# A change to a kernel

A Trainium2 kernel in Tile. Each change is traced through the code before it is run; then its result is given, and at the end why.

## The inputs

From the reference program:

~~~python
D_MODEL = 1024
BATCH = 1
SEQ = 512
DEPTH = 2
DA_HEADS = 4
DA_QK_DIM = 64
DA_V_DIM = 2 * DA_QK_DIM
DA_QK_WIDTH = DA_HEADS * 2 * DA_QK_DIM
DA_WIDTH = DA_HEADS * DA_V_DIM
ROPE_THETA = 500000.0
ROT_DIM = DA_QK_DIM // 4
Q_BLOCK = 128
HG_HEADS = 4
HG_K_DIM = 128
HG_V_DIM = 128
HG_K_WIDTH = HG_HEADS * HG_K_DIM
HG_V_WIDTH = HG_HEADS * HG_V_DIM
HG_CHUNK = 64
FFN_HIDDEN = -(-8 * D_MODEL // (3 * 256)) * 256
NORM_EPS = 1e-6
IN_SIZES = (DA_QK_WIDTH, DA_QK_WIDTH, DA_WIDTH,
            HG_K_WIDTH, HG_K_WIDTH, HG_K_WIDTH, HG_V_WIDTH, HG_V_WIDTH,
            D_MODEL, D_MODEL)
IN_WIDTH = sum(IN_SIZES)
kernel_name = "hybrid_diffattn_hgrn2_gated_encoder"
_drawn_inputs = setup_inputs
def setup_inputs(seed: int = 0) -> dict:
    key = jax.random.key(seed)
    ks = jax.random.split(key, 18)
    nrm = jax.random.normal
    f32 = jnp.float32
    x = nrm(ks[0], (BATCH, SEQ, D_MODEL), f32)
    offset = jax.random.randint(ks[1], (BATCH, 1), 0, 1024, dtype=jnp.int32)
    positions = offset + jnp.arange(SEQ, dtype=jnp.int32)[None, :]
    w_in = nrm(ks[2], (DEPTH, D_MODEL, IN_WIDTH), f32) * D_MODEL ** -0.5
    da_lambda = nrm(ks[3], (DEPTH, 4, DA_QK_DIM), f32) * 0.1
    da_norm = 1.0 + 0.02 * nrm(ks[4], (DEPTH, DA_WIDTH), f32)
    hg_lb_logits = 0.5 * nrm(ks[5], (2, DEPTH, HG_K_WIDTH), f32)
    hg_norm = 1.0 + 0.02 * nrm(ks[6], (DEPTH, HG_V_WIDTH), f32)
    w_a = nrm(ks[7], (DEPTH, DA_WIDTH, D_MODEL), f32) * DA_WIDTH ** -0.5
    w_b = nrm(ks[8], (DEPTH, HG_V_WIDTH, D_MODEL), f32) * HG_V_WIDTH ** -0.5
    w_o = nrm(ks[9], (DEPTH, D_MODEL, D_MODEL), f32) * D_MODEL ** -0.5
    attn_norm = 1.0 + 0.02 * nrm(ks[10], (DEPTH, D_MODEL), f32)
    ffn_norm = 1.0 + 0.02 * nrm(ks[11], (DEPTH, D_MODEL), f32)
    w_gate = nrm(ks[12], (DEPTH, D_MODEL, FFN_HIDDEN), f32) * D_MODEL ** -0.5
    w_up = nrm(ks[13], (DEPTH, D_MODEL, FFN_HIDDEN), f32) * D_MODEL ** -0.5
    w_down = nrm(ks[14], (DEPTH, FFN_HIDDEN, D_MODEL), f32) * FFN_HIDDEN ** -0.5
    final_norm = 1.0 + 0.02 * nrm(ks[15], (D_MODEL,), f32)
    return {"x": x, "positions": positions, "w_in": w_in, "da_lambda": da_lambda,
            "da_norm": da_norm, "hg_lb_logits": hg_lb_logits, "hg_norm": hg_norm,
            "w_a": w_a, "w_b": w_b, "w_o": w_o, "attn_norm": attn_norm,
            "ffn_norm": ffn_norm, "w_gate": w_gate, "w_up": w_up, "w_down": w_down,
            "final_norm": final_norm}
def setup_inputs(seed=0):
    import zlib
    import numpy as np
    out = dict(_drawn_inputs(seed))
    spreads = {}
    factors = {'da_norm': 4.741, 'hg_norm': 6.614, 'ffn_norm': 2.972, 'final_norm': 2.865}
    for name, (base, spread) in spreads.items():
        noise = np.random.default_rng([zlib.crc32(name.encode()), seed]).standard_normal(out[name].shape)
        drawn = base * np.exp(spread * noise) if base else spread * noise
        out[name] = __import__('jax').numpy.asarray(drawn.astype(out[name].dtype))
    for name, factor in factors.items():
        out[name] = (out[name] * factor).astype(out[name].dtype)
    return out
~~~

## The kernel

This version passes the check below.

~~~python
import math
from contextlib import ExitStack
import concourse.bass as bass
import concourse.tile as tile
from concourse import mybir
from concourse.masks import make_identity
from concourse._compat import with_exitstack
F32 = mybir.dt.float32
F32R = mybir.dt.float32r
I32 = mybir.dt.int32
I8 = mybir.dt.int8
AF = mybir.ActivationFunctionType
ALU = mybir.AluOpType
AX = mybir.AxisListType
PSUM = bass.MemoryType.PSUM
P = 128
D = 1024
DC = D // P
T = 512
TC = T // P
LAYERS = 2
HEADS = 4
FFN = 2816
FC = FFN // P
EPS = 1e-6
THETA = 500000.0
ROT = 16
FAC = 4
A_Q, A_K, A_V, B_Q, B_FF, B_FB, B_I, B_G, G_A, G_B = (
    0, 512, 1024, 1536, 2048, 2560, 3072, 3584, 4096, 5120)
V_ATT, V_FFN, V_DA, V_HG, V_LB = 0, 16, 32, 40, 48
def _bits(x, n):
    m, e = math.frexp(x)
    return math.ldexp(math.floor(m * (1 << n)), e - n)
@with_exitstack
def kernel_body(
    ctx: ExitStack,
    tc: tile.TileContext,
    x: bass.AP,
    small: bass.AP,
    positions: bass.AP,
    w_in: bass.AP,
    da_lambda: bass.AP,
    w_a: bass.AP,
    w_b: bass.AP,
    w_o: bass.AP,
    w_gate: bass.AP,
    w_up: bass.AP,
    w_down: bass.AP,
    final_norm: bass.AP,
    out: bass.AP,
):
    nc = tc.nc
    PE, DVE, ACT, POOL = nc.tensor, nc.vector, nc.scalar, nc.gpsimd
    load = nc.sync.dma_start
    urgent = tc.high_priority
    def act(o, i, func, bias=None, scale=None, accum=None):
        kw = {}
        if bias is not None:
            kw["bias"] = bias
        if scale is not None:
            kw["scale"] = scale
        if accum is not None:
            kw["accum_out"] = accum
        return ACT.activation(o, i, func, **kw)
    def tt(o, a, b, op):
        return DVE.tensor_tensor(o, a, b, op)
    def stt(o, a, s, b, op0, op1):
        return DVE.scalar_tensor_tensor(o, a, s, b, op0, op1)
    def tsc(o, a, s1, s2, op0, op1=None):
        if op1 is None:
            return DVE.tensor_scalar(o, a, s1, None, op0)
        return DVE.tensor_scalar(o, a, s1, s2, op0, op1)
    def split_act(src, hi, lo):
        return ACT.copy(hi, src), tt(lo, src, hi.bitcast(F32), ALU.subtract)
    def behind(ins, other):
        tc.add_manual_dep(ins.ins, other.ins.name,
                          mybir.DependencyInfo(mybir.DependencyClass.NoSync, mybir.DependencyReason.DATA),
                          reason="keep the tensor engine from waiting")
    cp = ctx.enter_context(tc.tile_pool(name="const", bufs=1))
    wp = ctx.enter_context(tc.tile_pool(name="wraw", bufs=2))
    hp = ctx.enter_context(tc.tile_pool(name="wsplit", bufs=3))
    pm = ctx.enter_context(tc.tile_pool(name="pmain", bufs=4, space=PSUM))
    pside = ctx.enter_context(tc.tile_pool(name="pside", bufs=4, space=PSUM))
    sm = ctx.enter_context(tc.tile_pool(name="small", bufs=2))
    def bank(name="s"):
        return pside.tile([P, T], F32, tag="s", name=name)
    def mbank(name="m"):
        return pm.tile([P, T], F32, tag="m", name=name)
    ident = cp.tile([P, P], F32, name="ident")
    make_identity(nc, ident)
    ones = cp.tile([P, P], F32, name="ones")
    DVE.memset(ones, 1.0)
    ones_r = cp.tile([P, P], F32R, name="ones_r")
    DVE.tensor_copy(ones_r, ones)
    eps = cp.tile([P, 1], F32, name="eps")
    DVE.memset(eps, EPS)
    one = cp.tile([P, 1], F32, name="one")
    DVE.memset(one, 1.0)
    seg = cp.tile([P, 8 * 65], F32, name="seg")
    DVE.memset(seg, 1.0)
    DVE.memset(seg.rearrange("p (b c) -> p b c", c=65)[:, :, 0:1], 0.0)
    masks = cp.tile([P, 5, P], I8, name="masks")
    vecs = cp.tile([P, 64], F32, name="vecs")
    cos = cp.tile([P, TC, 8], F32, name="cos")
    sin = cp.tile([P, TC, 8], F32, name="sin")
    dcoef = cp.tile([P, LAYERS, 2], F32, name="dcoef")
    lbt = cp.tile([P, 8], F32, name="lbt")
    ln1m = cp.tile([P, 8], F32, name="ln1m")
    dgain = cp.tile([P, 8], F32, name="dgain")
    xT = cp.tile([P, DC, T], F32, name="xT")
    hh = cp.tile([P, DC, T], F32R, tag="hh", name="hh")
    hl = cp.tile([P, DC, T], F32R, tag="hl", name="hl")
    rbc = cp.tile([P, T], F32, name="rbc")
    rcol = cp.tile([P, TC], F32, name="rcol")
    rcol8 = cp.tile([P, TC], F32, name="rcol8")
    sacc = cp.tile([P, T], F32, name="sacc")
    ready = {}
    def normed(src, c, gain):
        hi = act(hh[:, c, :], src, AF.Copy, scale=gain)
        return hi, stt(hl[:, c, :], src, gain, hh[:, c, :].bitcast(F32), ALU.mult, ALU.subtract)
    def squares(c, first):
        if first:
            act(sacc, xT[:, c, :], AF.Square)
        else:
            sq = sm.tile([P, T], F32, tag="sq", name="sq")
            act(sq, xT[:, c, :], AF.Square)
            tt(sacc, sacc, sq, ALU.add)
    def absorb(c, gain, first):
        normed(xT[:, c, :], c, gain)
        squares(c, first)
    def rsqrt_mean(o, ps, n):
        act(o, ps, AF.Ln, bias=eps, scale=1.0 / n)
        return act(o, o, AF.Exp, scale=-0.5)
    def row_scale(cols):
        sh = sm.tile([P, T], F32R, tag="sqh", name="sqh", bufs=1)
        sl = sm.tile([P, T], F32R, tag="sql", name="sql", bufs=1)
        _, mark = split_act(sacc, sh, sl)
        ps = bank("ssx")
        behind(PE.matmul(ps, ones_r, sh, start=True, stop=False), mark)
        PE.matmul(ps, ones_r, sl, start=False, stop=True)
        done = rsqrt_mean(rbc, ps, D)
        if cols:
            pt = bank("rt")
            for i in range(TC):
                PE.transpose(pt[:, i * P:(i + 1) * P], rbc[:, i * P:(i + 1) * P], ident)
            DVE.tensor_copy(rcol, pt.rearrange("p (i c) -> p i c", c=P)[:, :, 0])
            tsc(rcol8, rcol, 0.125, None, ALU.mult)
        return done
    def wload(src):
        _, k, c = src.shape
        raw = wp.tile([P, 2048], F32, tag="raw", name="raw")
        v = raw[:, :k * c].rearrange("p (k c) -> p k c", c=c)
        load(v, src)
        return v
    def wsplit(v):
        _, k, c = v.shape
        hi = hp.tile([P, 1024], F32R, tag="hi", name="hi")[:, :k * c].rearrange("p (k c) -> p k c", c=c)
        lo = hp.tile([P, 1024], F32R, tag="lo", name="lo")[:, :k * c].rearrange("p (k c) -> p k c", c=c)
        split_act(v, hi, lo)
        return hi, lo
    def rows(w, k0, nk, c0, n):
        return w[k0 * P:(k0 + nk) * P, c0:c0 + n].rearrange("(k p) c -> p k c", p=P)
    def mm3(ps, lh, ll, rh, rl, start, stop):
        PE.matmul(ps, lh, rh, start=start, stop=False)
        PE.matmul(ps, lh, rl, start=False, stop=False)
        PE.matmul(ps, ll, rh, start=False, stop=stop)
    def project_fm(w, cols, evac, k=DC, ah=None, al=None):
        ah = hh if ah is None else ah
        al = hl if al is None else al
        width = 2048 // k
        i = 0
        while i < len(cols):
            n = 1
            parts = ready.pop(cols[i], None)
            if parts is None:
                while n * P < width and i + n < len(cols) and cols[i + n] == cols[i] + n * P:
                    n += 1
                with urgent():
                    raw = wload(rows(w, 0, k, cols[i], n * P))
            for j in range(n):
                with urgent():
                    wh, wl = parts or wsplit(raw[:, :, j * P:(j + 1) * P])
                ps = mbank()
                for c in range(k):
                    mm3(ps, wh[:, c, :], wl[:, c, :], ah[:, c, :], al[:, c, :], c == 0, c == k - 1)
                with urgent():
                    evac(i + j, ps)
            i += n
    def project_tm(w, c0, evac):
        ps = [mbank() for _ in range(TC)]
        for g in range(2):
            with urgent():
                raw = wload(rows(w, 4 * g, 4, c0, 512))
            for s in range(2):
                with urgent():
                    wh, wl = wsplit(raw[:, 2 * s:2 * s + 2, :])
                for t in range(TC):
                    for j in range(2):
                        c = 4 * g + 2 * s + j
                        tok = slice(t * P, (t + 1) * P)
                        mm3(ps[t], hh[:, c, tok], hl[:, c, tok], wh[:, j, :], wl[:, j, :],
                            c == 0, c == DC - 1)
        for t in range(TC):
            with urgent():
                evac(t, ps[t])
    lnexp = ACT.preload_act_table_set("natural_log_exp_and_others")
    for j in range(5):
        b = 1 << j
        m = masks[:, j, :]
        POOL.memset(m, 1)
        POOL.affine_select(out=m, in_=m, pattern=[[-b, P // b], [0, b]], base=0, channel_multiplier=1,
                           compare_op=ALU.is_ge, fill=0)
        POOL.affine_select(out=m, in_=m, pattern=[[b, P // b], [0, b]], base=b - 1, channel_multiplier=-1,
                           compare_op=ALU.is_ge, fill=0)
    with tc.tile_pool(name="init", bufs=1, reuse_waits="tile") as ip:
        posi = ip.tile([P, TC], I32, name="posi")
        lam = ip.tile([P, 512], F32, name="lam")
        chunks = lambda c, n: load(xT[:, c:c + n, :], x[c * P:(c + n) * P, :].rearrange("(c p) t -> p c t", p=P))
        scale = lambda c, n: norms.extend(normed(xT[:, i, :], i, vecs[:, V_ATT + i:V_ATT + i + 1])
                                          for i in range(c, c + n))
        norms = []
        with urgent():
            ACT.dma_start(vecs, small)
            first = [wp.tile([P, 2048], F32, tag="raw", name="raw")[:, :DC * P].rearrange("p (k c) -> p k c", c=P)
                     for _ in range(2)]
            chunks(0, 1)
            load(first[0][:, 0:4, :], rows(w_in[0], 0, 4, B_FF + 0 * P, P))
            load(first[0][:, 4:8, :], rows(w_in[0], 4, 4, B_FF + 0 * P, P))
            chunks(1, 2)
            chunks(3, 2)
            load(first[1][:, 0:8, :], rows(w_in[0], 0, 8, B_FF + 1 * P, P))
            chunks(5, 3)
            load(posi, positions.rearrange("o (c p) -> p (o c)", p=P))
        load(lam, da_lambda.rearrange("l a b -> (l a b)").unsqueeze(0).to_broadcast([P, 512]))
        with urgent():
            for i in range(2):
                ready[B_FF + i * P] = [hp.tile([P, 1024], F32R, tag=tag, name=tag).rearrange("p (k c) -> p k c", c=P)
                                       for tag in ("hi", "lo")]
            def split(i, k0, n):
                hi, lo = ready[B_FF + i * P]
                k = slice(k0, k0 + n)
                norms.append(split_act(first[i][:, k, :], hi[:, k, :], lo[:, k, :]))
            split(0, 0, 4)
            scale(0, 1)
            scale(1, 1)
            split(0, 4, 4)
            scale(2, 2)
            split(1, 0, 4)
            scale(4, 2)
            split(1, 4, 4)
            scale(6, 2)
            for a, b in zip(norms, norms[1:]):
                for j in range(2):
                    behind(b[j], a[j])
        with tc.issue_after(norms[-1][1].ins):
            for c in range(DC):
                squares(c, c == 0)
        with tc.issue_after(norms[-1][1].ins):
            lv = lam.rearrange("p (g j e) -> p g j e", j=2, e=64)
            lp = ip.tile([P, 4, 64], F32, name="lp")
            tt(lp, lv[:, :, 0, :], lv[:, :, 1, :], ALU.mult)
            ls = ip.tile([P, 4], F32, name="ls")
            DVE.tensor_reduce(ls, lp, AX.X, ALU.add)
            act(ls, ls, AF.Exp)
            for l in range(LAYERS):
                lam_init = 0.8 - 0.6 * math.exp(-0.3 * l)
                DVE.memset(dcoef[:, l, 0:1], 1.0)
                tt(dcoef[:, l, 1:2], ls[:, 2 * l + 1:2 * l + 2], ls[:, 2 * l:2 * l + 1], ALU.subtract)
                tsc(dcoef[:, l, 1:2], dcoef[:, l, 1:2], -lam_init, None, ALU.add)
                tsc(dgain[:, 4 * l:4 * l + 4], vecs[:, V_DA + 4 * l:V_DA + 4 * l + 4],
                    1.0 - lam_init, None, ALU.mult)
            lg = vecs[:, V_LB:V_LB + 16].rearrange("p (d l h) -> p d l h", d=2, l=2)
            sme = ip.tile([P, 2, 2, 4], F32, name="sme")
            smx = ip.tile([P, 2, 4], F32, name="smx")
            tt(smx, lg[:, :, 0, :], lg[:, :, 1, :], ALU.max)
            for l in range(2):
                tt(sme[:, :, l, :], lg[:, :, l, :], smx, ALU.subtract)
            sme_f = sme.rearrange("p d l h -> p (d l h)")
            act(sme_f, sme_f, AF.Exp)
            tt(smx, sme[:, :, 0, :], sme[:, :, 1, :], ALU.add)
            smx_f = smx.rearrange("p d h -> p (d h)")
            DVE.reciprocal(smx_f, smx_f)
            for l in range(2):
                tt(sme[:, :, l, :], sme[:, :, l, :], smx, ALU.mult)
            lbv = lbt.rearrange("p (d h) -> p d h", d=2)
            tt(lbv, sme[:, :, 0, :], sme[:, :, 1, :], ALU.add)
            tt(lbv, lbv, sme[:, :, 0, :], ALU.subtract)
            act(ln1m, lbt, AF.Ln, bias=one, scale=-1.0)
            scaled_in = row_scale(True)
            sins = []
            invf = ip.tile([P, 8], F32, name="invf")
            for i in range(8):
                DVE.memset(invf[:, i:i + 1], THETA ** (-2.0 * i / ROT))
            posf = ip.tile([P, TC], F32, name="posf")
            DVE.tensor_copy(posf, posi)
            ang = ip.tile([P, TC, 8], F32, name="ang")
            tt(ang, posf.unsqueeze(2).to_broadcast([P, TC, 8]),
               invf.unsqueeze(1).to_broadcast([P, TC, 8]), ALU.mult)
            ang = ang.rearrange("p a b -> p (a b)")
            magic = 1.5 * 2.0 ** 23
            tau = 2.0 * math.pi
            c1 = _bits(tau, 8)
            c2 = _bits(tau - c1, 8)
            c3 = _bits(tau - c1 - c2, 8)
            c4 = tau - c1 - c2 - c3
            lim = 3.1415925
            for dst, quarter in ((sin, 0.0), (cos, 0.25)):
                n = ip.tile([P, 32], F32, tag="n", name="n")
                nh = ip.tile([P, 32], F32, tag="nh", name="nh")
                r = ip.tile([P, 32], F32, tag="r", name="r")
                tsc(n, ang, 1.0 / tau, quarter, ALU.mult, ALU.add)
                tsc(n, n, magic, None, ALU.add)
                tsc(n, n, -magic, None, ALU.add)
                tsc(nh, n, 1.0 / 256, magic, ALU.mult, ALU.add)
                tsc(nh, nh, -magic, 256.0, ALU.add, ALU.mult)
                tt(n, n, nh, ALU.subtract)
                stt(r, nh, -c1, ang, ALU.mult, ALU.add)
                for part, c in ((n, c1), (nh, c2), (n, c2), (nh, c3), (n, c3), (nh, c4), (n, c4)):
                    stt(r, part, -c, r, ALU.mult, ALU.add)
                if quarter:
                    tsc(r, r, 0.5 * math.pi, None, ALU.add)
                tsc(r, r, lim, -lim, ALU.min, ALU.max)
                with tc.issue_after(scaled_in.ins):
                    sins.append(act(dst.rearrange("p a b -> p (a b)"), r, AF.Sin))
            with tc.issue_after(sins[-1].ins):
                lnexp = ACT.preload_act_table_set("natural_log_exp_and_others")
    def sigmoid(v):
        act(v, v, AF.Exp, scale=-1.0)
        act(v, v, AF.Ln, bias=one)
        return act(v, v, AF.Exp, scale=-1.0)
    def head_squares(ps):
        sq = sm.tile([P, T], F32, tag="sq", name="hsq")
        act(sq, ps, AF.Square)
        sh = sm.tile([P, T], F32R, tag="sqh", name="sqh", bufs=1)
        sl = sm.tile([P, T], F32R, tag="sql", name="sql", bufs=1)
        first = ACT.copy(sh, sq)
        tt(sl, sq, sh.bitcast(F32), ALU.subtract)
        return (ps, sq, sh, sl), first
    def head_norm(ps, sq, sh, sl, gain, mark):
        ss = bank("hss")
        mm = PE.matmul(ss, ones_r, sh, start=True, stop=False)
        if mark is not None:
            behind(mm, mark)
        PE.matmul(ss, ones_r, sl, start=False, stop=True)
        rsqrt_mean(sq, ss, P)
        stt(sq, ps, gain, sq, ALU.mult, ALU.mult)
        return sq
    def hgrn_head(l, h, q, z, sg, vB, oh, ol, hgp):
        flat = lambda v: v.rearrange("p d c -> p (d c)")
        blocks = lambda v: v.rearrange("p (b c) -> p b c", c=64)
        lk = hgp.tile([P, 2, T], F32, tag="lk", name="lk")
        cum = hgp.tile([P, 2, 8, 65], F32, tag="cum", name="cum")
        DVE.memset(cum[:, :, :, 0:1], 0.0)
        g16 = cum.rearrange("p d b c -> p (d b) c")[:, :, 1:65]
        lk16, z16 = blocks(flat(lk)), blocks(flat(z))
        act(lk, z, AF.Abs)
        act(lk, lk, AF.Exp, scale=-1.0)
        act(lk, lk, AF.Ln, bias=one)
        if l == 0:
            stt(g16, z16, 0.0, lk16, ALU.min, ALU.subtract)
            tt(lk16, g16, z16, ALU.subtract)
        else:
            stt(flat(lk), flat(z), 0.0, flat(lk), ALU.min, ALU.subtract)
            for d in range(2):
                col = slice(4 * d + h, 4 * d + h + 1)
                tsc(lk[:, d, :], lk[:, d, :], ln1m[:, col], None, ALU.add)
            act(g16, lk16, AF.Exp)
            for d in range(2):
                col = slice(4 * d + h, 4 * d + h + 1)
                act(cum[:, d, :, 1:65], cum[:, d, :, 1:65], AF.Ln, bias=lbt[:, col])
            tt(g16, g16, lk16, ALU.max)
            tt(lk, lk, z, ALU.subtract)
        kk = z
        act(kk, lk, AF.Exp)
        k0, k1 = kk[:, 0, :], kk[:, 1, :]
        tt(k0, k0, k1, ALU.add)
        ev = lambda v, i: v.rearrange("p b (c two) -> p b c two", two=2)[:, :, :, i]
        tt(ev(blocks(k1), 1), ev(blocks(lk[:, 0, :]), 0), ev(cum[:, 0, :, 1:65], 1), ALU.add)
        tt(ev(blocks(k1), 0), ev(blocks(lk[:, 1, :]), 1), ev(cum[:, 1, :, 1:65], 0), ALU.add)
        act(k1, k1, AF.Exp)
        tt(kk, kk, q.unsqueeze(1).to_broadcast([P, 2, T]), ALU.mult)
        for d in range(2):
            row = cum[:, d].rearrange("p b c -> p (b c)")
            DVE.tensor_tensor_scan(row, seg, row, 0.0, ALU.mult, ALU.add)
        cf, cb, xb = cum[:, 0, :, 1:65], cum[:, 1, :, 1:65], cum[:, 1, :, 0:64]
        af, ab = blocks(lk[:, 0, :]), blocks(lk[:, 1, :])
        tt(af, af, cf, ALU.subtract)
        tt(ab, ab, xb, ALU.add)
        tot = cum[:, :, :, 64]
        pre = sm.tile([P, 2, 4, 2], F32, tag="pre", name="pre")
        suf = sm.tile([P, 2, 4, 2], F32, tag="suf", name="suf")
        dec = sm.tile([P, 2, 4], F32, tag="dec", name="dec")
        t2 = tot.rearrange("p d (b two) -> p d b two", two=2)
        DVE.memset(pre[:, :, :, 0], 0.0)
        DVE.tensor_copy(pre[:, :, :, 1], t2[:, :, :, 0])
        DVE.tensor_copy(suf[:, :, :, 1], t2[:, :, :, 1])
        tt(suf[:, :, :, 0], t2[:, :, :, 0], t2[:, :, :, 1], ALU.add)
        act(dec, suf[:, :, :, 0], AF.Exp)
        def chunk_states(d):
            f = hgp.tile([P, 2, T], F32, tag="fac", name="fs", bufs=FAC)
            early, late = slice(0, 6), slice(2, 8)
            span = lambda v, r: v[:, d].rearrange("p b two -> p (b two)")[:, r].unsqueeze(2).to_broadcast([P, 6, 64])
            Q, K = blocks(f[:, 0, :]), blocks(f[:, 1, :])
            if d == 0:
                qr, kr = late, early
                tt(Q[:, qr], cf[:, qr], span(pre, qr), ALU.add)
                tt(K[:, kr], af[:, kr], span(suf, kr), ALU.add)
            else:
                qr, kr = early, late
                tt(Q[:, qr], span(suf, qr), xb[:, qr], ALU.subtract)
                tt(K[:, kr], ab[:, kr], span(pre, kr), ALU.add)
            act(Q[:, qr], Q[:, qr], AF.Exp)
            act(K[:, kr], K[:, kr], AF.Exp)
            qc, kc = slice(qr.start * 64, qr.stop * 64), kr.start // 2
            tt(f[:, 0, qc], f[:, 0, qc], q[:, qc], ALU.mult)
            return f, kc
        def turned(f, kc):
            pt = bank("kt")
            for i in range(3):
                c = (kc + i) * P
                PE.transpose(pt[:, i * P:(i + 1) * P], f[:, 1, c:c + P], ident)
            kt = hgp.tile([P, 3, P], F32, tag="kt", name="kt")
            return kt, ACT.copy(kt.rearrange("p i c -> p (i c)"), pt[:, :3 * P])
        def states(d, kt, kc, *marks):
            ps = bank("st")
            for i in range(3):
                mm = PE.matmul(ps[:, i * P:(i + 1) * P], kt[:, i, :], vB[:, kc + i, h * P:(h + 1) * P],
                               start=True, stop=True)
                for mark in marks:
                    behind(mm, mark)
            S = hgp.tile([P, 3, P], F32, tag=f"S{d}", name="S")
            order = (0, 1, 2) if d == 0 else (2, 1, 0)
            for n, i in enumerate(order):
                if n == 0:
                    DVE.tensor_copy(S[:, i, :], ps[:, i * P:(i + 1) * P])
                else:
                    stt(S[:, i, :], S[:, order[n - 1], :], dec[:, d, kc + i:kc + i + 1],
                        ps[:, i * P:(i + 1) * P], ALU.mult, ALU.add)
            return S
        def level(L):
            f = hgp.tile([P, 2, T], F32, tag="fac", name="fl", bufs=FAC)
            Q, K = blocks(f[:, 0, :]), blocks(f[:, 1, :])
            if L == 64:
                side = lambda v, i: v.rearrange("p (b two) c -> p b two c", two=2)[:, :, i]
                of, ob = [tot[:, d].rearrange("p (b two) -> p b two", two=2)[:, :, 0:1].to_broadcast([P, 4, 64])
                          for d in range(2)]
                act(side(Q, 1), side(cf, 1), AF.Exp)
                act(side(K, 1), side(ab, 1), AF.Exp)
                tt(side(Q, 0), ob, side(xb, 0), ALU.subtract)
                tt(side(K, 0), side(af, 0), of, ALU.add)
                act(side(Q, 0), side(Q, 0), AF.Exp)
                mark = act(side(K, 0), side(K, 0), AF.Exp)
            else:
                side = lambda v, i: v.rearrange("p b (n two c) -> p b n two c", two=2, c=L)[:, :, :, i]
                mid = lambda v: side(v, 0)[:, :, :, L - 1:L].to_broadcast([P, 8, 32 // L, L])
                of, ob = mid(cf), mid(cb)
                tt(side(Q, 1), side(cf, 1), of, ALU.subtract)
                tt(side(K, 1), side(ab, 1), ob, ALU.subtract)
                tt(side(Q, 0), ob, side(xb, 0), ALU.subtract)
                tt(side(K, 0), side(af, 0), of, ALU.add)
                mark = act(f, f, AF.Exp)
            tt(f[:, 0, :], f[:, 0, :], q, ALU.mult)
            return f[:, 1, :], f[:, 0, :], mark
        A = hgp.tile([P, TC, P], F32, tag="A", name="A")
        def scores(K, Q, mark):
            ps = bank("sc")
            for s in range(TC):
                c = slice(s * P, (s + 1) * P)
                mm = PE.matmul(ps[:, c], K[:, c], Q[:, c], start=True, stop=True)
                behind(mm, mark)
            return ps.rearrange("p (i c) -> p i c", c=P), mm
        def place(L, pv):
            if L == 64:
                ACT.copy(A, pv)
            elif L >= 16:
                for i in range(64 // L):
                    c = slice(i * 2 * L, (i + 1) * 2 * L)
                    ACT.copy(A[c, :, c], pv[c, :, c])
            else:
                j = (2 * L).bit_length() - 1 if L else 0
                DVE.copy_predicated(A, masks[:, j, :].unsqueeze(1).to_broadcast([P, TC, P]), pv)
        ff, fk = chunk_states(0)
        fb, bk = chunk_states(1)
        kf, _ = turned(ff, fk)
        kb, turn = turned(fb, bk)
        done = None
        for L in (64, 32, 16, 8, 4, 2):
            *kq, mark = level(L)
            if L == 32:
                S = [states(0, kf, fk, turn, mark), states(1, kb, bk, turn, mark)]
            if done is not None:
                place(done[0], scores(*done[1], mark)[0])
            done = (L, kq)
        kh = hgp.tile([P, 2, T], F32R, tag="fac", name="kh", bufs=FAC)
        kl = hgp.tile([P, 2, T], F32R, tag="fac", name="kl", bufs=FAC)
        mark = ACT.copy(kh, kk)
        tt(kl, kk, kh.bitcast(F32), ALU.subtract)
        pv, mark = scores(*done[1], mark)
        place(2, pv)
        for i in (1, 0):
            ps = bank("nr")
            behind(PE.matmul(ps, ones_r, kh[:, i, :], start=True, stop=False), mark)
            PE.matmul(ps, ones_r, kl[:, i, :], start=False, stop=True)
            place(i, ps.rearrange("p (i c) -> p i c", c=P))
        po = bank("po")
        last = None
        for c in range(TC):
            tok = slice(c * P, (c + 1) * P)
            terms = [(vB[:, c, h * P:(h + 1) * P], A[:, c, :])]
            if c < TC - 1:
                terms.insert(0, (S[1][:, c, :], fb[:, 0, tok]))
            if c > 0:
                terms.insert(0, (S[0][:, c - 1, :], ff[:, 0, tok]))
            for i, (a, b) in enumerate(terms):
                mm = PE.matmul(po[:, tok], a, b, start=i == 0, stop=i == len(terms) - 1)
                if last is not None:
                    behind(mm, last)
                last = mm
        g = V_HG + 4 * l + h
        parts, first = head_squares(po)
        with tc.issue_after(first.ins):
            mark = sigmoid(sg)
        o = head_norm(*parts, vecs[:, g:g + 1], mark)
        tt(o, o, sg, ALU.mult)
        split_act(o, oh, ol)
    def rope(v, tp):
        w = v.rearrange("p t (g e) -> p t g e", e=64)
        x1, x2 = w[:, :, :, 0:8], w[:, :, :, 8:16]
        cb = cos.unsqueeze(2).to_broadcast([P, TC, 8, 8])
        sb = sin.unsqueeze(2).to_broadcast([P, TC, 8, 8])
        tmp = tp.tile([P, 2, T], F32, tag="e", name="rp", bufs=2).rearrange("p a (b t g e) -> p (a b) t g e", b=2, t=TC, e=8)
        a, b, c, d = [tmp[:, i] for i in range(4)]
        tt(a, x1, cb, ALU.mult)
        tt(b, x2, sb, ALU.mult)
        tt(c, x2, cb, ALU.mult)
        tt(d, x1, sb, ALU.mult)
        tt(x1, a, b, ALU.subtract)
        tt(x2, c, d, ALU.add)
    def attention(l, aq, ak, avh, avl, oh, ol, ap):
        def operands(h):
            half = [slice(0, 64), slice(64, 128)]
            turned = []
            for src in (aq, ak):
                pt = bank("qkt")
                for t in range(TC):
                    PE.transpose(pt[:, t * P:(t + 1) * P], src[:, t, h * P:(h + 1) * P], ident)
                turned.append(pt)
            q2 = ap.tile([P, 2, T], F32R, tag="q2", name="q2", bufs=1)
            ka = ap.tile([P, 2, T], F32R, tag="ka", name="ka", bufs=1)
            kb = ap.tile([P, 2, T], F32R, tag="kb", name="kb", bufs=1)
            for pt, dst, swapped in ((turned[0], q2, None), (turned[1], ka, kb)):
                for c in range(2):
                    own, other = half[c], half[1 - c]
                    hi = dst[own, c, :]
                    ACT.copy(hi, pt[own, :])
                    mark = tt(dst[other, c, :], pt[own, :], hi.bitcast(F32), ALU.subtract)
                    if swapped is not None:
                        ACT.copy(swapped[other, c, :], pt[own, :])
                        mark = tt(swapped[own, c, :], pt[own, :], hi.bitcast(F32), ALU.subtract)
            return (q2, ka, kb), mark
        def exps(q2, ka, kb, t, mark):
            tok = slice(t * P, (t + 1) * P)
            nm = sm.tile([P, 2], F32, tag="nm", name="nm")
            den = sm.tile([P, 2], F32, tag="den", name="den")
            e = ap.tile([P, 2, T], F32, tag="e", name="e", bufs=2)
            ps = [bank("qk") for c in range(2)]
            for c in range(2):
                mm = PE.matmul(ps[c], q2[:, c, tok], ka[:, c, :], start=True, stop=False)
                if t == 0 and c == 0:
                    behind(mm, mark)
                PE.matmul(ps[c], q2[:, c, tok], kb[:, c, :], start=False, stop=True)
            for c in range(2):
                DVE.tensor_reduce(nm[:, c:c + 1], ps[c], AX.X, ALU.max, negate=True)
                mark = act(e[:, c, :], ps[c], AF.Exp, bias=nm[:, c:c + 1], accum=den[:, c:c + 1])
            return e, den, mark
        def weights(e, den):
            DVE.reciprocal(den, den)
            tt(den, den, dcoef[:, l, :], ALU.mult)
            tsc(e[:, 1, :], e[:, 1, :], den[:, 1:2], None, ALU.mult)
            return stt(e[:, 0, :], e[:, 0, :], den[:, 0:1], e[:, 1, :], ALU.mult, ALU.add)
        def values(h, wh, wl, mark):
            po = bank("ao")
            hc = slice(h * P, (h + 1) * P)
            for s in range(TC):
                if s == 0 and mark is not None:
                    behind(PE.matmul(po, avh[:, s, hc], wh[:, s, :], start=True, stop=False), mark)
                    PE.matmul(po, avh[:, s, hc], wl[:, s, :], start=False, stop=False)
                    PE.matmul(po, avl[:, s, hc], wh[:, s, :], start=False, stop=False)
                else:
                    mm3(po, avh[:, s, hc], avl[:, s, hc], wh[:, s, :], wl[:, s, :], s == 0, s == TC - 1)
            return head_squares(po)[0]
        def finish(h, parts, mark):
            o = head_norm(*parts, dgain[:, 4 * l + h:4 * l + h + 1], mark)
            split_act(o, oh[:, h, :], ol[:, h, :])
        todo = [(h, t) for h in range(HEADS) for t in range(TC)]
        ops, mark = operands(0)
        e, den, _ = exps(*ops, 0, mark)
        for n, (h, t) in enumerate(todo):
            mark = weights(e, den)
            if t == 0:
                if h:
                    parts = values(h - 1, wh, wl, mark)
                wh = ap.tile([P, TC, T], F32R, tag="wh", name="wh", bufs=1)
                wl = ap.tile([P, TC, T], F32R, tag="wl", name="wl", bufs=1)
            elif t == 1 and h:
                finish(h - 1, parts, mark)
            w, mark = e, None
            if n + 1 < len(todo):
                if t == TC - 1:
                    ops, mark = operands(h + 1)
                e, den, mark = exps(*ops, todo[n + 1][1], mark)
            pt = bank("wt")
            for s in range(TC):
                tr = PE.transpose(pt[:, s * P:(s + 1) * P], w[:, 0, s * P:(s + 1) * P], ident)
                if mark is not None:
                    behind(tr, mark)
            tok = slice(t * P, (t + 1) * P)
            split_act(pt.rearrange("p (s c) -> p s c", c=P), wh[:, :, tok], wl[:, :, tok])
        finish(HEADS - 1, values(HEADS - 1, wh, wl, None), None)
    last_silu = None
    for l in range(LAYERS):
        win = w_in[l]
        an = [vecs[:, V_FFN + 8 * l + c:V_FFN + 8 * l + c + 1] for c in range(DC)]
        with ExitStack() as mix:
            gp = mix.enter_context(tc.tile_pool(name=f"mix{l}", bufs=1, reuse_waits="tile"))
            obh = gp.tile([P, HEADS, T], F32R, tag="obh", name="obh")
            obl = gp.tile([P, HEADS, T], F32R, tag="obl", name="obl")
            aq = gp.tile([P, TC, 512], F32, name="aq")
            ak = gp.tile([P, TC, 512], F32, name="ak")
            gb = gp.tile([P, DC, T], F32, name="gb")
            def to_tm(dst, sc):
                return lambda t, ps: act(dst[:, t, :], ps, AF.Copy, scale=sc[:, t:t + 1])
            def scaled(dst):
                return lambda i, ps: tt(dst(i), ps, rbc, ALU.mult)
            def gate_b(i0, n):
                project_fm(win, [G_B + (i0 + i) * P for i in range(n)], scaled(lambda i: gb[:, i0 + i, :]))
                for i in range(i0, i0 + n, 1):
                    sigmoid(gb[:, i:min(i + 1, i0 + n), :])
            with tc.tile_pool(name=f"hgrn{l}", bufs=2, reuse_waits="tile") as hgp:
                vB = hgp.tile([P, TC, 512], F32, name="vB", bufs=1)
                heads = {}
                def gates_in(h0):
                    for h in (h0, h0 + 1):
                        heads[h] = (hgp.tile([P, T], F32, tag="q", name="q"),
                                    hgp.tile([P, 2, T], F32, tag="z", name="z"),
                                    hgp.tile([P, T], F32, tag="sg", name="sg"))
                    for d, c0 in ((0, B_FF), (1, B_FB)):
                        project_fm(win, [c0 + h0 * P, c0 + (h0 + 1) * P],
                                   scaled(lambda i: heads[h0 + i][1][:, d, :]))
                    project_fm(win, [B_Q + h0 * P, B_Q + (h0 + 1) * P], scaled(lambda i: heads[h0 + i][0]))
                def gates_out(h0):
                    project_fm(win, [B_G + h0 * P, B_G + (h0 + 1) * P], scaled(lambda i: heads[h0 + i][2]))
                def run(h):
                    hgrn_head(l, h, *heads[h], vB, obh[:, h, :], obl[:, h, :], hgp)
                gates_in(0)
                project_tm(win, B_I, to_tm(vB, rcol))
                gates_out(0)
                with tc.issue_after(lnexp.ins):
                    run(0)
                run(1)
                project_tm(win, A_Q, to_tm(aq, rcol8))
                gates_in(2)
                gates_out(2)
                run(2)
                run(3)
                project_tm(win, A_K, to_tm(ak, rcol))
                gate_b(0, 4)
            with tc.tile_pool(name=f"merge{l}", bufs=1, reuse_waits="tile") as gm, ExitStack() as late:
                oah = gm.tile([P, HEADS, T], F32R, name="oah")
                oal = gm.tile([P, HEADS, T], F32R, name="oal")
                avh = gm.tile([P, TC, 512], F32R, name="avh")
                avl = gm.tile([P, TC, 512], F32R, name="avl")
                def values(t, ps):
                    act(avh[:, t, :], ps, AF.Copy, scale=rcol[:, t:t + 1])
                    stt(avl[:, t, :], ps, rcol[:, t:t + 1], avh[:, t, :].bitcast(F32), ALU.mult, ALU.subtract)
                project_tm(win, A_V, values)
                with tc.tile_pool(name=f"attn{l}", bufs=1, reuse_waits="tile") as ap:
                    rope(aq, ap)
                    rope(ak, ap)
                    attention(l, aq, ak, avh, avl, oah, oal, ap)
                    gate_b(4, 4)
                    project_fm(w_b[l], [i * P for i in range(DC)],
                               lambda i, ps: tt(gb[:, i, :], gb[:, i, :], ps, ALU.mult),
                               k=4, ah=obh, al=obl)
                    ga = [gp.tile([P, HEADS, T], F32, tag=tag, name="ga") for tag in ("obh", "obl")]
                    for j in range(2):
                        project_fm(win, [G_A + (4 * j + i) * P for i in range(4)], scaled(lambda i: ga[j][:, i, :]))
                        for i in range(0, 4, 1):
                            sigmoid(ga[j][:, i:i + 1, :])
                mp = late.enter_context(tc.tile_pool(name=f"mrg{l}", bufs=1, reuse_waits="tile"))
                mh = mp.tile([P, DC, T], F32R, name="mh")
                ml = mp.tile([P, DC, T], F32R, name="ml")
                def merge(i, ps):
                    g = ga[i // 4][:, i % 4, :]
                    tt(g, g, ps, ALU.mult)
                    tt(gb[:, i, :], gb[:, i, :], g, ALU.add)
                    split_act(gb[:, i, :], mh[:, i, :], ml[:, i, :])
                project_fm(w_a[l], [i * P for i in range(DC)], merge, k=4, ah=oah, al=oal)
                def residual(i, ps):
                    tt(xT[:, i, :], xT[:, i, :], ps, ALU.add)
                    absorb(i, an[i], i == 0)
                project_fm(w_o[l], [i * P for i in range(DC)], residual, ah=mh, al=ml)
                row_scale(False)
        with tc.tile_pool(name=f"ffn{l}", bufs=2, reuse_waits="tile") as fp:
            gh = fp.tile([P, FC, T], F32R, name="gh", bufs=1)
            gl = fp.tile([P, FC, T], F32R, name="gl", bufs=1)
            for f0 in range(0, FC, 2):
                with urgent():
                    rg = wload(rows(w_gate[l], 0, DC, f0 * P, 256))
                    ru = wload(rows(w_up[l], 0, DC, f0 * P, 256))
                for f in (f0, f0 + 1):
                    c0 = slice((f - f0) * P, (f - f0 + 1) * P)
                    tmp = []
                    for raw in (rg, ru):
                        with urgent():
                            wh, wl = wsplit(raw[:, :, c0])
                        ps = mbank()
                        for c in range(DC):
                            mm3(ps, wh[:, c, :], wl[:, c, :], hh[:, c, :], hl[:, c, :], c == 0, c == DC - 1)
                        s = fp.tile([P, T], F32, tag=f"gu{len(tmp)}", name="gu")
                        with urgent():
                            tt(s, ps, rbc, ALU.mult)
                            if not tmp:
                                last_silu = act(s, s, AF.Silu)
                        tmp.append(s)
                    with urgent():
                        tt(tmp[0], tmp[0], tmp[1], ALU.mult)
                        split_act(tmp[0], gh[:, f, :], gl[:, f, :])
            with tc.issue_after(last_silu.ins):
                lnexp = ACT.preload_act_table_set("natural_log_exp_and_others")
            groups = [(0, 8), (8, 8), (16, 6)]
            if l < LAYERS - 1:
                nn = [vecs[:, V_ATT + 8 * (l + 1) + c:V_ATT + 8 * (l + 1) + c + 1] for c in range(DC)]
                for c0 in range(0, DC, 2):
                    ps = [mbank(), mbank()]
                    for k0, nk in groups:
                        with urgent():
                            raw = wload(rows(w_down[l], k0, nk, c0 * P, 256))
                        for j in range(2):
                            with urgent():
                                wh, wl = wsplit(raw[:, :, j * P:(j + 1) * P])
                            for k in range(nk):
                                f = k0 + k
                                mm3(ps[j], wh[:, k, :], wl[:, k, :], gh[:, f, :], gl[:, f, :],
                                    f == 0, f == FC - 1)
                    for j in range(2):
                        with urgent():
                            tt(xT[:, c0 + j, :], xT[:, c0 + j, :], ps[j], ALU.add)
                            absorb(c0 + j, nn[c0 + j], c0 + j == 0)
                with tc.issue_after(lnexp.ins):
                    row_scale(True)
            else:
                xt = cp.tile([P, TC, D], F32, tag="hh", name="xt")
                fng = cp.tile([P, D], F32, tag="hl", name="fng")
                load(fng, final_norm.unsqueeze(0).to_broadcast([P, D]))
                for t in range(TC):
                    for half in range(2):
                        pt = bank("xt")
                        for c in range(4):
                            PE.transpose(pt[:, c * P:(c + 1) * P],
                                         xT[:, 4 * half + c, t * P:(t + 1) * P], ident)
                        ACT.copy(xt[:, t, half * 512:(half + 1) * 512], pt)
                ps = [[mbank(), mbank()] if t < 2 else [bank(), bank()] for t in range(TC)]
                order = [(k, t, half) for k in range(FC - 3) for t in range(TC) for half in range(2)]
                order += [(k, t, half) for t in range(TC) for half in range(2) for k in range(FC - 3, FC)]
                sp = {}
                for k, t, half in order:
                    if k not in sp:
                        with urgent():
                            if k % 2 == 0:
                                raw = wload(rows(w_down[l], k, 2, 0, D))
                            sp[k] = wsplit(raw[:, k % 2:k % 2 + 1, :])
                    wh, wl = sp[k]
                    tok, cs = slice(t * P, (t + 1) * P), slice(half * 512, (half + 1) * 512)
                    mm3(ps[t][half], gh[:, k, tok], gl[:, k, tok], wh[:, 0, cs], wl[:, 0, cs],
                        k == 0, k == FC - 1)
                for t in range(TC):
                    ss = sm.tile([P, 2], F32, tag="fss", name="fss")
                    v = [xt[:, t, half * 512:(half + 1) * 512] for half in range(2)]
                    for half in range(2):
                        tt(v[half], v[half], ps[t][half], ALU.add)
                        sq = sm.tile([P, T], F32, tag="sq", name="sqf")
                        act(sq, v[half], AF.Square, accum=ss[:, half:half + 1])
                    tt(ss[:, 0:1], ss[:, 0:1], ss[:, 1:2], ALU.add)
                    for half in range(2):
                        tt(v[half], v[half], fng[:, half * 512:(half + 1) * 512], ALU.mult)
                    with tc.issue_after(lnexp.ins):
                        rsqrt_mean(ss[:, 0:1], ss[:, 0:1], D)
                    act(v[0], v[0], AF.Copy, scale=ss[:, 0:1])
                    tsc(v[1], v[1], ss[:, 0:1], None, ALU.mult)
                    for half in range(2):
                        load(out[0, t * P:(t + 1) * P, half * 512:(half + 1) * 512], v[half])
_INS = ['x', 'small', 'positions', 'w_in', 'da_lambda', 'w_a', 'w_b', 'w_o', 'w_gate', 'w_up', 'w_down', 'final_norm']
_OUTS = [((1, 512, 1024), 'float32')]
def _layout(inputs):
    import numpy as _np
    vectors = [_np.asarray(inputs[name]).reshape(-1, P) for name in (
        "attn_norm", "ffn_norm", "da_norm", "hg_norm", "hg_lb_logits")]
    return dict(inputs, x=_np.asarray(inputs["x"])[0].T, small=_np.concatenate(vectors).T)
def kernel(**inputs):
    import numpy as _np
    import concourse.bacc as _bacc
    import concourse.tile as _tile
    from concourse import mybir as _mybir
    from concourse.bass_utils import run_bass_kernel_spmd as _run
    nc = _bacc.Bacc("TRN2", target_bir_lowering=False, num_devices=1, dynamic_dma_scratch_size=1024)
    inputs = _layout(inputs)
    arrays, args = {}, []
    for name in _INS:
        a = _np.ascontiguousarray(inputs[name])
        arrays[f"in_{name}_dram"] = a
        args.append(nc.dram_tensor(f"in_{name}_dram", a.shape, _mybir.dt.from_np(a.dtype), kind="ExternalInput").ap())
    for i, (shape, dtype) in enumerate(_OUTS):
        dt = _mybir.dt.from_np(_np.dtype(dtype))
        args.append(nc.dram_tensor(f"out_{i}_dram", shape, dt, kind="ExternalOutput").ap())
    with _tile.TileContext(nc) as tc:
        kernel_body(tc, *args)
    r = _run(nc, [arrays], core_ids=[0])
    got = tuple(r.results[0][f"out_{i}_dram"] for i in range(len(_OUTS)))
    return got[0]
~~~

## The check

Each version is built for the chip and then run in the instruction-level simulator with its race detector on. The run must end, and the outputs must be finite and agree with the reference within bounds. A version can fail by a data race, a semaphore race, a deadlock, NaN or inf, wrong values, a read of memory that it has not written, or a refusal by the build. The simulator fills memory that was never written with NaN and refuses most reads of bytes that still belong to an earlier tile. Tile gives a tile its slot at its first write; tiles of one tag take their slots in the order in which the code first writes them, while other ready work may be reordered; a deadlock over slots is found when the kernel is built.

## Change 1, to the kernel above

~~~diff
--- before.py
+++ after.py
@@ -655,9 +655,10 @@
                     hgrn_head(l, h, *heads[h], vB, obh[:, h, :], obl[:, h, :], hgp)
                 gates_in(0)
                 project_tm(win, B_I, to_tm(vB, rcol))
-                gates_out(0)
+                pass
                 with tc.issue_after(lnexp.ins):
                     run(0)
+                gates_out(0)
                 run(1)
                 project_tm(win, A_Q, to_tm(aq, rcol8))
                 gates_in(2)
~~~

### Trace

1. Hunk 1 replaces `gates_out(0)` with `pass` after `project_tm(win, B_I, ...)`. Hunk 2 puts `gates_out(0)` back between `run(0)` and `run(1)`. Touched: pool `hgrn{l}` tag `sg` (`[P, T]` F32, bufs=2, 2 KiB per slot), PSUM tag `m`, and weight tags `raw`, `hi`, `lo`. No shape, size or explicit semaphore changes.

2. Writers of `sg`. `gates_in(0)` creates `heads[0]` and `heads[1]`, each with `hgp.tile([P, T], F32, tag="sg", name="sg")`. It then fills index 1 through `heads[h0 + i][1][:, d, :]` (B_FF, then B_FB) and index 0 through `heads[h0 + i][0]` (B_Q). Index 2 gets nothing there. Its only projection is in `gates_out`: `scaled(lambda i: heads[h0 + i][2])`, which is `tt(dst(i), ps, rbc, ALU.mult)`.

3. Do the other operands of `run(0)` remain written? q and z come from `gates_in(0)`. `vB` comes from `project_tm(win, B_I, to_tm(vB, rcol))`, four evacuations for t = 0..3. `rbc` and `rcol` come from `row_scale(True)` in the init block. These are untouched by the move.

4. Readers of `sg`. `run(0)` calls `hgrn_head(l, 0, *heads[0], ...)`, so `sg` is `heads[0][2]`. Near its end, `mark = sigmoid(sg)` issues `act(v, v, AF.Exp, scale=-1.0)`, then Ln, then Exp in place, and `tt(o, o, sg, ALU.mult)` follows. The first access to `heads[0][2]` in program order is therefore the Exp activation, which has `sg` as both input and output.

5. Could the moved projection still be scheduled ahead, since its evacuation is under `with urgent():`? Priority reorders ready work only. Dependencies are taken from accesses in code order, so the later `tt` into `heads[0][2]` is a write after the sigmoid's accesses and after the read in `tt(o, o, sg, ...)`. It is held behind them and cannot supply the Exp's input.

6. Does the Exp deadlock for want of a slot? Its output is `sg`, so it is also the tile's first write and can take slot 0 of two. `heads[1][2]` is first written by `gates_out(0)` at i=1 and takes slot 1. Later `gates_out(2)` needs two slots: slot 0 frees after the `gates_out(0)` write to `heads[0][2]`, slot 1 after `run(1)`. No cycle appears.

7. PSUM tag `m` has four banks. `gates_out(0)` takes one for each of two output blocks, each evacuated by a `tt` that waits only on head 0's finished accesses. `run(0)` uses the `s` banks, not `m`. Tags `raw`, `hi` and `lo` are likewise not used in `hgrn_head`, so that work waits on nothing from the moved call.

8. What bytes does the Exp see at l=0? Before layer 0 the stack above the constants held the `init` pool: `lam` 2 KiB, `lp` 1 KiB, and small tiles after that, below about 6 KiB. If pools stack in order, `mix0` covers that area with `obh` (4*512*4 = 8192 bytes), so the `hgrn0` tiles above it lie on fresh bytes. The exact placement is not printed. Fresh bytes hold the NaN fill, and bytes of an earlier tile would be refused. In both cases nothing has written this tile.

9. Other heads at l=0: `run(1)` comes after `gates_out(0)`, so `heads[1][2]` is filled. `run(2)` and `run(3)` follow `gates_out(2)`. Only head 0 has the defect, repeated at l=1, where the `sg` slot may cover bytes used in layer 0 by the merge, attention or ffn pools.

10. Does the value matter, or is it dead? `tt(o, o, sg, ALU.mult)` feeds `split_act(o, oh, ol)` into `obh[:, 0, :]`, which the `w_b` projection contracts into every block of `gb` and then the residual. A NaN there would reach all of the output. The later true gate for head 0 is written and never read.

11. Weighing: the certain fault, on every schedule, is the Exp of `sigmoid(sg)` in `run(0)` reading a tile with no prior write. NaN spreading to the output comes second; wrong finite values would need stale bytes to be accepted. No race, slot cycle or space fault was found. The forecast is a failure on the read of never-written memory.

Verdict before the run: it reads memory that it has not written, or goes out of bounds (chance of passing: 2 in 100).

### Result

The version read memory that it had not written, or went out of bounds.

~~~text
RuntimeError: Attempt to read data for sbuf tensor sg_297 (id: 65) accessed memory that's uninitialized
~~~

## Trying a fix

Steps 2, 4 and 11 found it: `sg_297` in the message is a tile of tag `sg`, likely `heads[0][2]`, which the Exp in `sigmoid(sg)` reads unwritten. Only head 0's gate must precede `run(0)`; head 1's can keep the later place.

~~~diff
--- before.py
+++ after.py
@@ -656,8 +656,8 @@
                 gates_in(0)
                 project_tm(win, B_I, to_tm(vB, rcol))
-                pass
+                project_fm(win, [B_G], scaled(lambda i: heads[0][2]))
                 with tc.issue_after(lnexp.ins):
                     run(0)
-                gates_out(0)
+                project_fm(win, [B_G + P], scaled(lambda i: heads[1][2]))
                 run(1)
                 project_tm(win, A_Q, to_tm(aq, rcol8))
~~~

Each gate tile is now written before its own sigmoid, in both layers. The `sg` tag still has two tiles for two slots per pair of heads, and `project_fm` works with a single column block, so no space is added. Each layer gains one weight load, with the 256-column load cut into two of 128; slots of `raw`, `hi` and `lo` rotate as before. The remaining risk is a race exposed by the changed order, which looks small. Chance of passing: 92 in 100.

The patched version passed the check.

The pass confirms that writing each head's gate before its own `sigmoid` is enough; the patched version was not run on a chip. No other read of an `sg` tile in the changed code lacks an earlier write, so the tile in the message is a `heads[0][2]`. The patch cures the fault. It gives up the later place for head 0's gate, keeps it for head 1's, and replaces one 256-column load by two of 128 per layer, so `raw` takes one tile more per layer and its two slots do not rotate exactly as before. Head 0's projection could instead go inside `hgrn_head`, before `sigmoid(sg)`; no run tried that. The rule would allow it, so "must precede `run(0)`" asks for more than the rule does.

## Why change 1 failed

The bytes of a tile that an instruction reads must, for most reads and for this Exp's, be written earlier in the traced program than that read; the rule comes from the code and the check's terms. Before the change, `gates_out(0)` stood ahead of `run(0)` and filled both heads' entries.

A chip would be harmed too (not run): in both layers, head 0 would be multiplied by a sigmoid of whatever SBUF held, and its projected gate would never be read.

The trace in hindsight. Steps 2, 4 and 5 decided it.

Step 1 miscounts the diff in "Hunk 2": one hunk, `@@ -655,9 +655,10 @@`, holds both edits. The move it describes is right.

Step 3 is too broad in "come from `row_scale(True)` in the init block": that holds for l=0; at l=1 `rbc` and `rcol` come from the `row_scale(True)` after the layer 0 FFN.

Step 7 is false in "a `tt` that waits only on head 0's finished accesses": both evacuations also wait for their matmuls, and the i=1 one writes `heads[1][2]`, which head 0 never touches. The patched version rests on that difference: head 1's gate can stay after `run(0)`.

Step 8 rested on a guess about pool placement. The word "uninitialized" in the message fits its branch of never-written bytes; the placement itself is not printed. Its 8192 bytes for `obh` recount correctly.

To carry over. When a call that fills one entry of a tuple of tiles is moved past a consumer that receives the whole tuple, find the writer of each entry and confirm that it is traced before that entry's first read; creating the tile writes nothing.
